# Rescheduling the gate SiLU, short convolution, mixed-tile loads and early output projection in the pipelined layer kernel

A Trainium2 kernel in raw Bass, reviewed for correctness before it was run.

## The reference

~~~python
import math
import jax, jax.numpy as jnp
from jax import lax
import numpy as np
D_MODEL = 1024
BATCH = 1
SEQ = 2048
DEPTH = 1
D_MIX = D_MODEL
CONV_WIDTH = D_MIX // 2
ATTN_WIDTH = D_MIX - CONV_WIDTH
HEAD_DIM = 64
N_ATTN_HEADS = ATTN_WIDTH // HEAD_DIM
CONV_K = 3
Q_BLOCK = 128
LN_EPS = 1e-5
DEEPNORM_ALPHA = (2.0 * DEPTH) ** 0.25
DEEPNORM_BETA = (8.0 * DEPTH) ** -0.25
PROJ_WIDTH = 4 * CONV_WIDTH + 4 * ATTN_WIDTH
kernel_name = "hymba_shortconv_stickbreaking_deepnorm"
def _layer_norm(y, gain, bias):
    y32 = y.astype(jnp.float32)
    mu = jnp.mean(y32, axis=-1, keepdims=True)
    var = jnp.mean(jnp.square(y32 - mu), axis=-1, keepdims=True)
    out = (y32 - mu) * lax.rsqrt(var + LN_EPS) * gain.astype(jnp.float32) + bias.astype(jnp.float32)
    return out.astype(y.dtype)
def _short_conv(b_gate, c_gate, h, conv_w):
    u = c_gate * h
    seq = u.shape[1]
    u_pad = jnp.pad(u, ((0, 0), (CONV_K - 1, 0), (0, 0)))
    y = conv_w[CONV_K - 1] * u_pad[:, CONV_K - 1:CONV_K - 1 + seq]
    for tap in range(CONV_K - 1):
        y = y + conv_w[tap] * u_pad[:, tap:tap + seq]
    return b_gate * y
def _stick_breaking_attention(q, k, v):
    bsz, seq, _ = q.shape
    out_dtype = v.dtype
    def heads(t):
        return t.reshape(bsz, seq, N_ATTN_HEADS, HEAD_DIM).transpose(0, 2, 1, 3).astype(jnp.float32)
    qh = heads(q) * (HEAD_DIM ** -0.5)
    kh, vh = heads(k), heads(v)
    n_blocks = seq // Q_BLOCK
    outs = []
    for blk in range(n_blocks):
        q0 = blk * Q_BLOCK
        kv_len = q0 + Q_BLOCK
        qb = qh[:, :, q0:kv_len]
        kb = kh[:, :, :kv_len]
        vb = vh[:, :, :kv_len]
        z = jnp.einsum('bhqd,bhkd->bhqk', qb, kb)
        t_pos = q0 + jnp.arange(Q_BLOCK)[:, None]
        s_pos = jnp.arange(kv_len)[None, :]
        strict = s_pos < t_pos
        neg_log_keep = jnp.where(strict, jax.nn.softplus(z), 0.0)
        after = lax.cumsum(neg_log_keep, axis=3, reverse=True) - neg_log_keep
        log_w = jax.nn.log_sigmoid(z) - after
        w = jnp.where(strict, jnp.exp(log_w), 0.0)
        outs.append(jnp.einsum('bhqk,bhkd->bhqd', w, vb))
    o = jnp.concatenate(outs, axis=2)
    return o.transpose(0, 2, 1, 3).reshape(bsz, seq, ATTN_WIDTH).astype(out_dtype)
def setup_inputs(seed: int = 0) -> dict:
    key = jax.random.key(seed)
    k_x, k_in, k_conv, k_out, k_g, k_b = jax.random.split(key, 6)
    x = jax.random.normal(k_x, (BATCH, SEQ, D_MODEL), jnp.float32)
    w_in = jax.random.normal(k_in, (DEPTH, D_MODEL, PROJ_WIDTH), jnp.float32) * (D_MODEL ** -0.5)
    conv_w = jax.random.normal(k_conv, (DEPTH, CONV_K, CONV_WIDTH), jnp.float32) * (CONV_K ** -0.5)
    w_out = jax.random.normal(k_out, (DEPTH, D_MIX, D_MODEL), jnp.float32) * (D_MIX ** -0.5) * DEEPNORM_BETA
    ln_gain = 1.0 + 0.05 * jax.random.normal(k_g, (DEPTH, D_MODEL), jnp.float32)
    ln_bias = 0.02 * jax.random.normal(k_b, (DEPTH, D_MODEL), jnp.float32)
    return {"x": x, "w_in": w_in, "conv_w": conv_w, "w_out": w_out,
            "ln_gain": ln_gain, "ln_bias": ln_bias}
def reference(x, w_in, conv_w, w_out, ln_gain, ln_bias):
    h_res = x
    for layer in range(DEPTH):
        proj = jnp.einsum('bsd,de->bse', h_res, w_in[layer])
        b_c, c_c, h_c, z_c, q, k, v, z_a = jnp.split(proj, 8, axis=-1)
        conv_out = jax.nn.silu(z_c) * _short_conv(b_c, c_c, h_c, conv_w[layer])
        attn_out = jax.nn.silu(z_a) * _stick_breaking_attention(q, k, v)
        mix = jnp.concatenate([conv_out, attn_out], axis=-1)
        sub = jnp.einsum('bse,ed->bsd', mix, w_out[layer])
        h_res = _layer_norm(DEEPNORM_ALPHA * h_res + sub, ln_gain[layer], ln_bias[layer])
    return h_res
_drawn_inputs = setup_inputs
def setup_inputs(seed=0):
    import zlib
    import numpy as np
    out = dict(_drawn_inputs(seed))
    spreads = {}
    factors = {'ln_bias': 2.702}
    for name, (base, spread) in spreads.items():
        noise = np.random.default_rng([zlib.crc32(name.encode()), seed]).standard_normal(out[name].shape)
        drawn = base * np.exp(spread * noise) if base else spread * noise
        out[name] = __import__('jax').numpy.asarray(drawn.astype(out[name].dtype))
    for name, factor in factors.items():
        out[name] = (out[name] * factor).astype(out[name].dtype)
    return out
~~~

## The kernel before

This version passed the check below.

Parts that the change does not touch are left out, as marked.

~~~python
import math
import concourse.bass as bass
from concourse import mybir
from contextlib import ExitStack
F32 = mybir.dt.float32
F16 = mybir.dt.float16
ALU = mybir.AluOpType
ACT = mybir.ActivationFunctionType
SEQ, D_MODEL, PROJ = 2048, 1024, 4096
CONV_W = ATTN_W = 512
HEAD_DIM = 64
CONV_K = 3
LN_EPS = 1e-5
ALPHA = 2.0 ** 0.25
PART = 128
DCH = D_MODEL // PART
QT = 512
NQT = SEQ // QT
SUB = QT // PART
NTB = SEQ // PART
PAIRS = ATTN_W // PART
CUT = 60000.0
ROOT = 8.0
X_SCALE, W_SCALE, P_SCALE = 16.0, 512.0, 1024.0
PROJ_SCALE = 1.0 / (X_SCALE * W_SCALE)
EXP_CLAMP = 40.0
TABLES = "natural_log_exp_and_others"
G_B, G_C, G_H, G_ZC, G_Q, G_K, G_V, G_ZA = range(8)
# ... lines 29 to 34 left out
BLOCKS = blocks_of_pair()
NB = len(BLOCKS)
SUMS_BEFORE = [sum(1 for _, b, _ in BLOCKS[:n] if b > 0) for n in range(NB + 1)]
SUMS = SUMS_BEFORE[NB]
TILE_END = {n: t for n, (t, b, _) in enumerate(BLOCKS) if b == 0}
UNITS_IN = [(G_Q, 0, 0), (G_K, 0, 1), (G_V, 0, 2)]
UNITS_IN += [(G_ZA, t, 3) for t in range(NQT)]
UNITS_IN += [(_g, t, _s) for t in reversed(range(NQT)) for _g, _s in ((G_C, 0), (G_H, 1), (G_B, 2), (G_ZC, 3))]
UNITS_NEXT = [(g, t, s) for t in (3, 2, 1) for g, s in ((G_Q, 0), (G_K, 1), (G_V, 2))]
UNITS_FIRST = UNITS_NEXT
N_FIRST, N_UNITS = len(UNITS_FIRST), len(UNITS_IN) + len(UNITS_NEXT)
G_OUT = 8
ROWS_EARLY = 2 * SUB
UNITS_OUT = [(G_OUT, r, h) for r in range(ROWS_EARLY) for h in range(2)]
PIECES = 6
STEP_COST, FIRST_COST, TAIL_COST = 350, 500, 250
LAST_UNIT_ZA, LAST_UNIT_ZC = 6, 22
FIRST_TAKEN = {5: [0], 7: [1], 10: [2], 12: [3], 14: [4], 15: [5, 6, 7, 8]}
UNIT_BEFORE_SCORES = 6
FIRST_OF_GROUP = {3: 0, 7: 1, 8: 2, 9: 3, 10: 4, 23: 5, 24: 6, 25: 7}
FREED_BY = {1: 0, 2: 1, 3: 2, 4: 6, 5: 19, 6: 20, 7: 21, 8: 22}
LAST_UNIT_UPPER = 14
STEPS_IN_LAST = (0, 18)
STEPS_OUT_LAST = ((20, 30), (31, 40))
def step_of_end(tile):
    return max(m for m, t in TILE_END.items() if t == tile)
def spread_over(pieces, first, last, steps):
    cost = [QT - BLOCKS[n][2] + STEP_COST if n < NB else TAIL_COST for n in range(first, last + 1)]
    if first == 0:
        cost[0] += FIRST_COST
    done, at = 0, 0
    for n in range(first, last + 1):
        done += cost[n - first]
        want = round(len(pieces) * done / sum(cost))
        while at < want:
            u, _ = pieces[at]
            if len(UNITS_IN) <= u and last == NB and first == 0:
                if n < step_of_end(UNITS_NEXT[u - len(UNITS_IN)][1]) + 1:
                    break
            steps[n].append(pieces[at])
            at += 1
    assert at == len(pieces)
# ... lines 77 to 88 left out
def layer_program(nc, x, x_blocks, w_blocks, conv_taps_in, w_out, ln_gain, ln_bias, out):
    mix_hi = nc.dram_tensor("mix_hi", [2 * PAIRS, PART, SEQ], F16, kind="Internal").ap()
    mix_lo = nc.dram_tensor("mix_lo", [2 * PAIRS, PART, SEQ], F16, kind="Internal").ap()
# ... lines 92 to 94 left out
    with ExitStack() as ctx:
        def sb(name, shape, dt):
            return ctx.enter_context(nc.sbuf_tensor(name, shape, dt))
        def sem(name):
            return ctx.enter_context(nc.semaphore(name))
# ... lines 100 to 136 left out
        w_scale = sb("w_scale", [PART, 1], F32)
        taps = sb("taps", [PART, PAIRS, CONV_K], F32)
        given = sb("given", [PART, 8], F32)
        stats = sb("stats", [PART, 2, 12], F32)
        mean_var = sb("mean_var", [PART, 2, 2], F32)
        log_var = sb("log_var", [PART, 2], F32)
        rstd = sb("rstd", [PART, 2], F32)
        arg = [ctx.enter_context(nc.psum_tensor(f"arg{i}", [PART, 2, QT], F32)) for i in range(2)]
        sums = ctx.enter_context(nc.psum_tensor("sums", [PART, QT], F32))
        o_acc = ctx.enter_context(nc.psum_tensor("o_acc", [PART, QT], F32))
        proj = [ctx.enter_context(nc.psum_tensor(f"proj{i}", [PART, QT], F32)) for i in range(2)]
        x_in = [buf[:, h * D_MODEL:(h + 1) * D_MODEL] for buf in (b_gate, z_conv, z_attn) for h in range(2)]
        NX = len(x_in)
        UPPER = SEQ - D_MODEL
        wo_hi, wo_lo = xt_hi[:, :, UPPER:SEQ], xt_lo[:, :, UPPER:SEQ]
        mx_hi, mx_lo = ([xt[:, :, i * QT:(i + 1) * QT] for i in range(2)] for xt in (xt_hi, xt_lo))
        rows = [buf[:, h * D_MODEL:(h + 1) * D_MODEL] for h in (1, 0) for buf in (b_gate, z_conv)]
        gain = u_conv[:, 0:D_MODEL]
        bias = u_conv[:, D_MODEL:2 * D_MODEL]
        NR = len(rows)
        consts_done = sem("consts_done")
        rows_done = sem("rows_done")
        taps_loaded = sem("taps_loaded")
        x_loaded = [sem(f"x_loaded{i}") for i in range(NX)]
        xh_done, xl_done = sem("xh_done"), sem("xl_done")
        w_loaded = [sem(f"w_loaded{i}") for i in range(2)]
        w_part = sem("w_part")
        w_ready = sem("w_ready")
        unit_done = sem("unit_done")
        proj_free = [sem(f"proj_free{i}") for i in range(2)]
        hi_done = sem("hi_done")
        z_ready = sem("z_ready")
# ... lines 169 to 194 left out
        PV_CREDIT, WTL_CREDIT, O_CREDIT, CML_CREDIT = 2, 1, 1, 2
        STORE_CREDIT = 32
        N_CONSTS, N_ROWS = 8 + 3, 10
        units_mid, steps_mid = schedule(False)
        units_last, steps_last = schedule(True)
        def plan(last):
            return (units_last, steps_last) if last else (units_mid, steps_mid)
        def unit_ends(last):
            _, steps = plan(last)
            ends = [[] for _ in range(NB + 1)]
            for n, mine in enumerate(steps):
                ends[n] += [u for u, i in mine if i == PIECES - 1]
            return ends
        def early_pieces(n, last):
            units, steps = plan(last)
            most = (len(steps[n]) + 1) // 2
            ended = [u for u, i in steps[n - 1] if i == PIECES - 1] if n >= 1 else []
            if any(u in (LAST_UNIT_ZA, LAST_UNIT_ZC) or (last and u == LAST_UNIT_UPPER) for u in ended):
                most = len(steps[n])
            for k, (u, _) in enumerate(steps[n][:most]):
                if not last and u >= len(UNITS_IN) and step_of_end(units[u][1]) + 1 == n:
                    return k
            return most
        def early_ends(n, last):
            mine = plan(last)[1][n]
            return [u for u, i in mine[:early_pieces(n, last)] if i == PIECES - 1] if n < NB else []
        def late_ends(n, last):
            return [u for u in unit_ends(last)[n] if u not in early_ends(n, last)]
        def end_of(last, unit):
            return next(n for n, us in enumerate(unit_ends(last)) if unit in us)
        def split_steps(last):
            out = [[] for _ in range(NB + 1)]
            for j, unit in FREED_BY.items():
                if not last or j <= 4:
                    out[end_of(last, unit)].append(j)
            return out
        def h_unit(tile):
            return UNITS_IN.index((G_H, tile, 1))
        def conv_events(n, last):
            first = end_of(last, LAST_UNIT_ZC) + 1
            starts = [first + 2 * k for k in range(NQT)]
            if last:
                upper = end_of(last, LAST_UNIT_UPPER) + 1
                starts = [upper, max(upper + 2, end_of(last, h_unit(1)) + 1), first, first + 1]
            out = []
            for k, at in enumerate(starts):
                if min(at, NB) == n:
                    out.append(("start", k))
                if min(at + 1, NB) == n:
                    out.append(("finish", k))
            return sorted(out, key=lambda e: (e[1], e[0] == "finish"))
        def out_weights_at(n, last):
            if not last:
                return []
            first = end_of(last, LAST_UNIT_UPPER) + 1
            return [c for c in range(DCH) if first + c == n]
        def rows_at(n, last):
            return [units_last[u][1] for u in unit_ends(last)[n] if u >= len(UNITS_IN) and units_last[u][2] == 1] \
                if last and 0 <= n <= NB else []
        def taken_count(p, u):
            return p * (N_UNITS // 2) + ((N_FIRST + u) // 2 + 1)
        IN_UNITS_DONE = N_FIRST + N_UNITS * (PAIRS - 1) + len(UNITS_IN)
        GROUPS = [G_ZA, G_C, G_H, G_B, G_ZC, G_Q, G_K, G_V, G_ZA, G_C]
        def row_of(r):
            return (NQT - 1 - r // SUB) * SUB + r % SUB
        def load_mixed(eng, m):
            t, i = NQT - 1 - m, m % 2
            eng.wait_ge(unit_done, IN_UNITS_DONE + (0 if m < 2 else 2 * SUB * (m - 1)))
            if m == 3:
                eng.wait_ge(mx_later, 32)
            stored = STORE_CREDIT + 32 * (NQT * (PAIRS - 1) + m + 1)
            eng.wait_ge(om_stored, stored)
            eng.wait_ge(cm_stored, stored)
            for src, dst in ((mix_hi, mx_hi[i]), (mix_lo, mx_lo[i])):
                eng.dma_start(dst, src.rearrange("c p t -> p c t")[:, :, t * QT:(t + 1) * QT])\
                    .then_inc(mx_loaded[i] if m < 2 else mx_later, 16)
        def load_row(eng, r, i):
            eng.dma_start(rows[i], x_rows[row_of(r)]).then_inc(row_loaded[i], 16)
        def load_group(sp_eng, g_index, slot, group, pair):
            sp_eng.dma_start(w_raw[:, slot, :, :].rearrange("p c m -> p (c m)"), w_blocks[group, pair])\
                .then_inc(w_loaded[slot], 16)
        @block.sync
        def _(eng):
# ... lines 278 to 294 left out
            def pair_stores(p, last):
                splits = split_steps(last)
                for n in range(NB + 1):
# ... lines 298 to 309 left out
                    if n - 1 in TILE_END:
                        t = TILE_END[n - 1]
                        k = NQT - 1 - t
                        eng.wait_ge(oml_done, p * NQT + (k + 1))
                        eng.dma_start(mix_hi[p + PAIRS, :, t * QT:(t + 1) * QT], om_hi[:, :]).then_inc(om_stored, 16)
                        eng.dma_start(mix_lo[p + PAIRS, :, t * QT:(t + 1) * QT], om_lo[:, :]).then_inc(om_stored, 16)
                    for c in out_weights_at(n, last):
                        if c == 0:
                            eng.wait_ge(w_ready, 3 + 8 * (PAIRS - 1) + 5)
                            load_out_weights(eng, 0)
                            load_out_weights(eng, 1)
                        if c + 2 < DCH:
                            eng.wait_ge(wol_done, c + 1)
                            load_out_weights(eng, c + 2)
                    if last and ("finish", 1) in conv_events(n, last):
                        eng.wait_ge(cm_stored, STORE_CREDIT + 32 * (NQT * (PAIRS - 1) + 2))
                        load_row(eng, 0, 0)
                        load_row(eng, 1, 1)
                    if last and ("finish", NQT - 1) in conv_events(n, last):
                        eng.wait_ge(cm_stored, STORE_CREDIT + 32 * NQT * PAIRS)
                        load_row(eng, 2, 2)
                        load_row(eng, 3, 3)
                        for name, dst in ((ln_gain, gain), (ln_bias, bias)):
                            eng.dma_start(dst, name[0:1, :].broadcast_to([PART, D_MODEL])).then_inc(affine_loaded, 16)
                    for m in range(NQT):
                        finish = next(s for s in range(NB + 1) if ("finish", m) in conv_events(s, last))
                        if last and n == max(finish, step_of_end(NQT - 1 - m) + 1, end_of(last, LAST_UNIT_ZC) + 1):
                            load_mixed(eng, m)
                    for r in rows_at(n - 1, last):
                        store_row(eng, r)
            def load_out_weights(eng, c):
                eng.dma_start(w_raw[:, c % 2, :, :].rearrange("p c m -> p (c m)"), wo_rows[c])\
                    .then_inc(wo_loaded[c % 2], 16)
            def store_row(eng, r):
                eng.wait_ge(row_done, r + 1)
                eng.dma_start(out_rows[row_of(r)], rows[r % NR]).then_inc(row_stored[r % NR], 16)
                if r >= 1 and r - 1 + NR < NTB:
                    eng.wait_ge(row_stored[(r - 1) % NR], 16 * ((r - 1) // NR + 1))
                    load_row(eng, r - 1 + NR, (r - 1) % NR)
            for p in range(PAIRS):
                pair_stores(p, p == PAIRS - 1)
            for r in rows_at(NB, True):
                store_row(eng, r)
            for r in range(ROWS_EARLY, NTB):
                store_row(eng, r)
            for i in range(NR):
                eng.wait_ge(row_stored[i], 16 * (NTB // NR))
        @block.tensor
        def _(pe):
            mm = nc.tensor.matmul
            def unit_products(unit):
                group, t, slot = unit
                prods = []
                if group == G_OUT:
                    r, half = t, slot
                    i, tok = r // SUB, slice(r % SUB * PART, (r % SUB + 1) * PART)
                    for c in range(DCH):
                        for a, b in ((mx_hi, wo_hi), (mx_hi, wo_lo), (mx_lo, wo_hi)):
                            prods.append((slice(0, QT), a[i][:, c, tok], b[:, c, half * QT:(half + 1) * QT],
                                          c == 0 and a is mx_hi and b is wo_hi,
# ... lines 370 to 386 left out
            def unit_piece(p, index, unit, piece, wait_weights):
# ... lines 388 to 390 left out
                if piece == 0:
                    if wait_weights is not None:
                        pe.wait_ge(w_ready, wait_weights)
                    if unit[0] == G_OUT and unit[2] == 0 and unit[1] % SUB == 0:
                        pe.wait_ge(wol_done, DCH)
                        pe.wait_ge(mx_loaded[unit[1] // SUB], 32)
                    uses = (N_FIRST + index) // 2
                    if index >= 0 or uses > 0:
                        pe.wait_ge(proj_free[bank], p * (N_UNITS // 2) + uses)
                for cols, lhs, rhs, start, stop in prods[piece * size:(piece + 1) * size]:
                    last = mm(proj[bank][:, cols], lhs, rhs, start=start, stop=stop)
                if piece == PIECES - 1:
                    last.then_inc(unit_done, 1)
            def pair_products(p, last, first_scores=False):
                units, steps = plan(last)
# ... lines 406 to 410 left out
                def scores(n):
# ... lines 412 to 414 left out
                    if t == NQT - 1 and b % SUB == SUB - 1:
                        for bank in range(2):
                            units_before = 3 * (NQT - b // SUB) + N_UNITS * (n // NB)
                            pe.wait_ge(proj_free[bank], p * (N_UNITS // 2) + (units_before + 1 - bank) // 2)
                    keys = slice(b * PART, (b + 1) * PART)
                    cols = slice(t * QT + c0, (t + 1) * QT)
# ... lines 421 to 487 left out
            for i, unit in enumerate(UNITS_FIRST):
                if i % 3 == 0:
                    pe.wait_ge(xl_done, (i // 3 + 1) * SUB)
                    pe.wait_ge(xh_done, (i // 3 + 1) * SUB)
                for piece in range(PIECES):
                    unit_piece(0, i - N_FIRST, unit, piece, i + 1 if i < 3 else None)
                if i == UNIT_BEFORE_SCORES:
                    pair_products(0, False, first_scores=True)
            pe.wait_ge(xl_done, NTB)
            pe.wait_ge(xh_done, NTB)
            with pe.Fori(0, PAIRS - 1) as p:
                pair_products(p, False)
            pair_products(PAIRS - 1, True)
            with pe.Fori(0, 2) as tile:
                pe.wait_ge(mx_later, tile * 32 + 32)
                for s in range(SUB):
                    pe.wait_ge(row_summed, tile * (2 * SUB) + 2 * (s - 2 + 1 + 2))
                    for half in range(2):
                        for c in range(DCH):
                            for m, (a, b) in enumerate(((xt_hi, wo_hi), (xt_hi, wo_lo), (xt_lo, wo_hi))):
                                last = mm(arg[s % 2][:, half, :], a[:, c, bass.ds(tile * QT + s * PART, PART)],
                                          b[:, c, half * QT:(half + 1) * QT],
                                          start=(c == 0 and m == 0), stop=(c == DCH - 1 and m == 2))
                        last.then_inc(sub_ready, 1)
        def high_place(unit):
            group, t, _ = unit
            tok = slice(t * QT, (t + 1) * QT)
            if group == G_V:
                return (v_hi[:, t * SUB:(t + 1) * SUB, :].rearrange("p s c -> p (s c)"),
                        v_lo[:, t * SUB:(t + 1) * SUB, :].rearrange("p s c -> p (s c)"))
            return (q_hi[:, tok], q_lo[:, tok]) if group == G_Q else (k_hi[:, tok], k_lo[:, tok])
        def first_hi(act, i):
            act.wait_ge(unit_done, i + 1)
            nc.scalar.activation(high_place(UNITS_FIRST[i])[0], proj[i % 2][:, :], ACT.Copy, scale=PROJ_SCALE)\
                .then_inc(hi_done, 1)
        def hi_count(u):
            return u + 1 if u < 3 else 3 + (u - len(UNITS_IN)) + 1
        def take_unit(act, p, u, unit):
            group, t, _ = unit
            bank = (N_FIRST + u) % 2
            tok = slice(t * QT, (t + 1) * QT)
            if group in (G_H, G_OUT):
                return
            act.wait_ge(unit_done, p * N_UNITS + (N_FIRST + u + 1))
            if group in (G_Q, G_K, G_V):
                nc.scalar.activation(high_place(unit)[0], proj[bank][:, :], ACT.Copy, scale=PROJ_SCALE)\
                    .then_inc(hi_done, 1)
                return
            dst = {G_ZA: z_attn[:, tok], G_B: b_gate[:, tok], G_ZC: z_conv[:, tok],
                   G_C: u_conv[:, CONV_K - 1 + t * QT:CONV_K - 1 + (t + 1) * QT]}[group]
            nc.scalar.activation(dst, proj[bank][:, :], ACT.Copy, scale=PROJ_SCALE).then_inc(proj_free[bank], 1)
        def gate_silu(act, p, u, unit, last):
            group = unit[0]
            bank = (N_FIRST + u) % 2
            halves = last and group == G_ZC
            if u in (LAST_UNIT_ZA, LAST_UNIT_ZC) or (halves and u == LAST_UNIT_UPPER):
                gate = z_attn if group == G_ZA else z_conv
                part = slice(0, SEQ) if not halves else slice(UPPER, SEQ) if u == LAST_UNIT_UPPER else slice(0, UPPER)
                for bk, back in ((bank, 0), (1 - bank, 1)):
                    act.wait_ge(proj_free[bk], taken_count(p, u - back))
                nc.scalar.activation(gate[:, part], gate[:, part], ACT.Silu).then_inc(silu_done, 1)
                nc.scalar.preload_act_table_set(TABLES)
        @block.scalar
        def _(act):
            act.wait_ge(consts_done, N_CONSTS)
            nc.scalar.preload_act_table_set(TABLES)
            def deviation(act, i, count):
                act.wait_ge(var_done, count)
                nc.scalar.activation(log_var[:, i % 2:i % 2 + 1], mean_var[:, i % 2, 1:2], ACT.Ln,
                                     bias=eps[:, :], scale=1.0 / W_SCALE ** 2).then_inc(log_done, 1)
                act.wait_ge(log_done, count)
                nc.scalar.activation(rstd[:, i % 2:i % 2 + 1], log_var[:, i % 2:i % 2 + 1], ACT.Exp,
                                     scale=-0.5).then_inc(rstd_done, 1)
            def pair_activations(p, last, first_blocks=False):
                units, _ = plan(last)
                def softplus_terms(n):
                    e = sp[:, n % 2, :, BLOCKS[n % NB][2]:QT]
# ... lines 565 to 578 left out
                for n in range(NB + 1):
                    more = n < NB and (not last or n + 2 < NB)
                    if n < NB:
                        c0 = BLOCKS[n][2]
                        act.wait_ge(arg_ready, p * NB + (n + 1))
                        act.wait_ge(wtl_done, p * NB + (n + WTL_CREDIT))
                        nc.scalar.activation(wt[:, :, c0:QT], arg[n % 2][:, :, c0:QT], ACT.Exp,
                                             bias=p_bias[:, :], scale=1.0 / ROOT).then_inc(wt_done, 1)
                        if not last or n + 1 < NB:
                            softplus_high(n + 1)
                        act.wait_ge(wt_done, p * NB + (n + 1))
                        act.wait_ge(pv_done, p * NB + (n - 2 + 1 + PV_CREDIT))
                        nc.scalar.activation(wt_hi[:, n % 2, :, c0:QT], wt[:, :, c0:QT], ACT.Copy)\
                            .then_inc(wth_done, 1)
                    for u in early_ends(n, last):
                        take_unit(act, p, u, units[u])
                        gate_silu(act, p, u, units[u], last)
                    if more:
                        softplus_terms(n + 2)
                    for u in late_ends(n, last):
                        take_unit(act, p, u, units[u])
                    for u in late_ends(n, last):
                        gate_silu(act, p, u, units[u], last)
                    for c in out_weights_at(n, last):
                        act.wait_ge(wo_loaded[c % 2], 16 * (c // 2 + 1))
                        if c == 0:
                            act.wait_ge(unit_done, N_FIRST + N_UNITS * (PAIRS - 1) + LAST_UNIT_UPPER + 1)
                        nc.scalar.activation(wo_hi[:, c, :], w_raw[:, c % 2, :, :].rearrange("p c m -> p (c m)"),
                                             ACT.Copy, scale=W_SCALE).then_inc(woh_done, 1)
                    for r in rows_at(n - 1, last):
                        deviation(act, r % NR, r + 1)
            for k in range(NTB):
                act.wait_ge(x_loaded[k % NX], 16 * (k // NX + 1))
                blk = NTB - 1 - k
                nc.scalar.activation(xt_hi[:, :, blk * PART:(blk + 1) * PART],
                                     x_in[k % NX].rearrange("p (c t) -> p c t", t=PART),
                                     ACT.Copy, scale=X_SCALE).then_inc(xh_done, 1)
                for i in FIRST_TAKEN.get(k, []):
                    first_hi(act, i)
                    if i == UNIT_BEFORE_SCORES:
                        pair_activations(0, False, first_blocks=True)
            with act.Fori(0, PAIRS - 1) as p:
                pair_activations(p, False)
            pair_activations(PAIRS - 1, True)
            for r in rows_at(NB, True):
                deviation(act, r % NR, r + 1)
            with act.Fori(0, 2) as tile:
                for s in range(SUB):
                    deviation(act, s, tile * SUB + (ROWS_EARLY + s + 1))
        def first_low(dve, i):
            dve.wait_ge(hi_done, i + 1)
            hi, lo = high_place(UNITS_FIRST[i])
            nc.vector.scalar_tensor_tensor(out=lo, in0=proj[i % 2][:, :], scalar=PROJ_SCALE, in1=hi, op0=ALU.mult,
                                           op1=ALU.subtract).then_inc(proj_free[i % 2], 1)
        @block.vector
        def _(dve):
# ... lines 635 to 647 left out
            dve.wait_ge(rows_done, N_ROWS)
            def half_statistics(i, half):
                nc.vector.bn_stats(stats[:, i % 2, 6 * half:6 * half + 6], rows[i][:, half * QT:(half + 1) * QT])\
                    .then_inc(stats_done, 1)
            def mean_and_variance(i, count):
                dve.wait_ge(stats_done, count(2))
                nc.vector.memset(given[:, 0:1], 0.0)
                nc.vector.bn_aggr(mean_var[:, i % 2, :], stats[:, i % 2, :]).then_inc(var_done, 1)
            def normalise(i, before):
                dve.wait_ge(var_done, before(1) + 1)
                dve.wait_ge(rstd_done, before(1) + 1)
                stt(out=rows[i], in0=rows[i], scalar=mean_var[:, i % 2, 0:1], in1=gain,
                    op0=ALU.subtract, op1=ALU.mult).then_inc(norm_step, 1)
                dve.wait_ge(norm_step, before(1) + 1)
                stt(out=rows[i], in0=rows[i], scalar=rstd[:, i % 2:i % 2 + 1], in1=bias,
                    op0=ALU.mult, op1=ALU.add).then_inc(row_done, 1)
            def pair_vectors(p, last, first_blocks=False):
# ... lines 665 to 670 left out
                def softplus_guard(n):
                    c0 = BLOCKS[n % NB][2]
                    dve.wait_ge(ln_done, p * NB + (n + 1))
                    stt(out=sp[:, n % 2, :, c0:QT], in0=arg[n % 2][:, :, c0:QT], scalar=1.0 / ROOT,
                        in1=sp[:, n % 2, :, c0:QT], op0=ALU.mult, op1=ALU.max).then_inc(sp_done, 1)
                def softplus_low(n):
                    c0 = BLOCKS[n % NB][2]
# ... lines 678 to 690 left out
                def take(u):
                    group, t, _ = units[u]
                    bank = (N_FIRST + u) % 2
                    if group == G_H:
                        dve.wait_ge(unit_done, p * N_UNITS + (N_FIRST + u + 1))
                        dve.wait_ge(proj_free[1 - bank], taken_count(p, u - 1))
                        at = u_conv[:, CONV_K - 1 + t * QT:CONV_K - 1 + (t + 1) * QT]
                        stt(out=at, in0=proj[bank][:, :], scalar=PROJ_SCALE, in1=at, op0=ALU.mult, op1=ALU.mult)\
                            .then_inc(proj_free[bank], 1)
                    elif group == G_OUT:
                        r, half = units[u][1:]
                        cols = slice(half * QT, (half + 1) * QT)
                        dve.wait_ge(unit_done, p * N_UNITS + (N_FIRST + u + 1))
                        if half == 0:
                            dve.wait_ge(row_loaded[r % NR], 16 * (r // NR + 1))
                        stt(out=rows[r % NR][:, cols], in0=rows[r % NR][:, cols], scalar=ALPHA * W_SCALE,
                            in1=proj[bank][:, :], op0=ALU.mult, op1=ALU.add).then_inc(proj_free[bank], 1)
                        dve.wait_ge(proj_free[bank], taken_count(p, u))
                        half_statistics(r % NR, half)
                        if half == 1:
                            mean_and_variance(r % NR, lambda per: per * (r + 1))
                    elif group in (G_Q, G_K, G_V):
                        dve.wait_ge(hi_done, p * 12 + (9 + hi_count(u)))
                        hi, lo = high_place(units[u])
                        stt(out=lo, in0=proj[bank][:, :], scalar=PROJ_SCALE, in1=hi, op0=ALU.mult,
                            op1=ALU.subtract).then_inc(proj_free[bank], 1)
                def conv_taps(t):
                    near = h_unit(max(0, NQT - 2 - t))
                    dve.wait_ge(proj_free[(N_FIRST + near) % 2], taken_count(p, near))
                    dve.wait_ge(cml_done, p * NQT + (t - 1 + CML_CREDIT))
                    y = y_conv[:, t % 2, :]
# ... lines 722 to 732 left out
                def take_output(t):
# ... lines 734 to 736 left out
                    if k == 0:
                        dve.wait_ge(silu_done, p * 2 + 1)
                    dve.wait_ge(om_stored, p * (32 * NQT) + (32 * k + STORE_CREDIT))
                    stt(out=o_gated[:, :], in0=o_acc[:, :], scalar=1.0 / P_SCALE,
                        in1=z_attn[:, t * QT:(t + 1) * QT], op0=ALU.mult, op1=ALU.mult).then_inc(o_taken, 1)
                    dve.wait_ge(o_taken, p * NQT + (k + 1 + O_CREDIT))
                    nc.vector.tensor_copy(om_hi[:, :], o_gated[:, :]).then_inc(omh_done, 1)
# ... lines 744 to 749 left out
                for n in range(NB + 1):
# ... lines 751 to 761 left out
                    if n - 1 in TILE_END:
                        take_output(TILE_END[n - 1])
                    for u in late_ends(n, last):
                        take(u)
                    for what, t in conv_events(n, last):
                        (conv_taps if what == "start" else conv_high)(t)
                    for c in out_weights_at(n, last):
                        dve.wait_ge(woh_done, c + 1)
                        stt(out=wo_lo[:, c, :], in0=w_raw[:, c % 2, :, :].rearrange("p c m -> p (c m)"),
                            scalar=W_SCALE, in1=wo_hi[:, c, :], op0=ALU.mult, op1=ALU.subtract).then_inc(wol_done, 1)
                    if 0 in rows_at(n - 1, last):
                        dve.wait_ge(affine_loaded, 32)
                        nc.vector.tensor_scalar(gain, gain, 1.0 / W_SCALE, None, ALU.mult).then_inc(gain_scaled, 1)
                        dve.wait_ge(gain_scaled, 1)
                    for r in rows_at(n - 1, last):
                        normalise(r % NR, lambda per, r=r: per * r)
            for k in range(NTB):
                dve.wait_ge(xh_done, k + 1)
                blk = NTB - 1 - k
                cols = slice(blk * PART, (blk + 1) * PART)
                stt(out=xt_lo[:, :, cols], in0=x_in[k % NX].rearrange("p (c t) -> p c t", t=PART),
                    scalar=X_SCALE, in1=xt_hi[:, :, cols], op0=ALU.mult, op1=ALU.subtract).then_inc(xl_done, 1)
                for i in FIRST_TAKEN.get(k, []):
                    first_low(dve, i)
                    if i == UNIT_BEFORE_SCORES:
                        pair_vectors(0, False, first_blocks=True)
            dve.wait_ge(taps_loaded, 16)
            with dve.Fori(0, PAIRS - 1) as p:
                pair_vectors(p, False)
            pair_vectors(PAIRS - 1, True)
            for r in rows_at(NB, True):
                normalise(r % NR, lambda per, r=r: per * r)
            with dve.Fori(0, 2) as tile:
                for s in range(SUB):
                    dve.wait_ge(row_loaded[s], tile * 16 + 16 * (ROWS_EARLY // NR + 1))
                    for half in range(2):
                        cols = slice(half * QT, (half + 1) * QT)
                        dve.wait_ge(sub_ready, tile * (2 * SUB) + (2 * s + half + 1))
                        stt(out=rows[s][:, cols], in0=rows[s][:, cols], scalar=ALPHA * W_SCALE,
                            in1=arg[s % 2][:, half, :], op0=ALU.mult, op1=ALU.add).then_inc(row_summed, 1)
                        dve.wait_ge(row_summed, tile * (2 * SUB) + (2 * s + half + 1 + 4))
                        half_statistics(s, half)
                    mean_and_variance(s, lambda per: tile * (SUB * per) + per * (ROWS_EARLY + s + 1))
                    normalise(s, lambda per: tile * (SUB * per) + per * (ROWS_EARLY + s))
        @block.gpsimd
        def _(pool):
# ... lines 808 to 815 left out
            for dst, value in fills:
                nc.gpsimd.memset(dst, value).then_inc(consts_done, 1)
            pool.wait_ge(consts_done, len(fills))
            for dst in (tri, future):
                nc.gpsimd.affine_select(out=dst[:, :], in_=dst[:, :], compare_op=ALU.is_ge, fill=0.0, **below)\
                    .then_inc(consts_done, 1)
            for dst, value in ((root_id, ROOT),):
                nc.gpsimd.affine_select(out=dst[:, :], in_=dst[:, :], compare_op=ALU.not_equal, fill=value, **below)\
                    .then_inc(consts_done, 1)
            def split_weights(slot, raw, loaded, ready_before):
                pool.wait_ge(w_loaded[raw], loaded)
                flat = lambda a: a.rearrange("p c m -> p (c m)")
                w = flat(w_raw[:, raw, :, :])
# ... lines 829 to 836 left out
            def pair_pool(p, last):
                splits = split_steps(last)
                for n in range(NB + 1):
# ... lines 840 to 844 left out
                    for j in splits[n]:
                        g = 3 + j
                        unit = FREED_BY[j]
                        pool.wait_ge(unit_done, p * N_UNITS + (N_FIRST + unit + 1))
                        split_weights(g % 4, g % 2, p * 64 + 16 * (g // 2 + 1), p * 16 + 2 * (g + 1))
                    for what, t in conv_events(n, last):
                        tok = slice((NQT - 1 - t) * QT, (NQT - t) * QT)
                        if what == "start":
                            pool.wait_ge(silu_done, p * 2 + (3 if last and t >= 2 else 2))
                            nc.gpsimd.tensor_tensor(b_gate[:, tok], b_gate[:, tok], z_conv[:, tok], ALU.mult)\
                                .then_inc(gates_done, 1)
# ... lines 856 to 871 left out
_OUT = ((1, SEQ, D_MODEL), "float32")
def kernel(**inputs):
# ... lines 874 to 887 left out
    for name, laid in laid_out.items():
        a = _np.ascontiguousarray(laid)
        arrays[f"in_{name}_dram"] = a
        args.append(nc.dram_tensor(f"in_{name}_dram", a.shape, _mybir.dt.from_np(a.dtype), kind="ExternalInput").ap())
    shape, dtype = _OUT
    args.append(nc.dram_tensor("out_0_dram", shape, _mybir.dt.from_np(_np.dtype(dtype)), kind="ExternalOutput").ap())
# ... lines 894 to 897 left out
~~~

## The change

The change smooths the ScalarE and PE timeline around the SiLU table switches and starts the output projection sooner in the last pair. SiLU calls get their own step (`silu_step`), and in the middle pairs the conv gate's SiLU moves to step 31, with the four convolution tiles on consecutive steps behind it. The two mixed-activation buffers swap places, so the first mixed tile reuses the token range whose projections finish earlier and can load before every input unit is done. Output rows then begin at step 19 instead of 20, and normalisation waits for the step after the last convolution event.

~~~diff
--- before.py
+++ after.py
@@ -53,10 +53,12 @@
 UNIT_BEFORE_SCORES = 6
 FIRST_OF_GROUP = {3: 0, 7: 1, 8: 2, 9: 3, 10: 4, 23: 5, 24: 6, 25: 7}
 FREED_BY = {1: 0, 2: 1, 3: 2, 4: 6, 5: 19, 6: 20, 7: 21, 8: 22}
 LAST_UNIT_UPPER = 14
+LAST_UNIT_SECOND = 18
+ZC_SILU_STEP = 31
 STEPS_IN_LAST = (0, 18)
-STEPS_OUT_LAST = ((20, 30), (31, 40))
+STEPS_OUT_LAST = ((19, 30), (31, 40))
 def step_of_end(tile):
     return max(m for m, t in TILE_END.items() if t == tile)
 def spread_over(pieces, first, last, steps):
     cost = [QT - BLOCKS[n][2] + STEP_COST if n < NB else TAIL_COST for n in range(first, last + 1)]
@@ -148,9 +150,9 @@
         x_in = [buf[:, h * D_MODEL:(h + 1) * D_MODEL] for buf in (b_gate, z_conv, z_attn) for h in range(2)]
         NX = len(x_in)
         UPPER = SEQ - D_MODEL
         wo_hi, wo_lo = xt_hi[:, :, UPPER:SEQ], xt_lo[:, :, UPPER:SEQ]
-        mx_hi, mx_lo = ([xt[:, :, i * QT:(i + 1) * QT] for i in range(2)] for xt in (xt_hi, xt_lo))
+        mx_hi, mx_lo = ([xt[:, :, i * QT:(i + 1) * QT] for i in (1, 0)] for xt in (xt_hi, xt_lo))
         rows = [buf[:, h * D_MODEL:(h + 1) * D_MODEL] for h in (1, 0) for buf in (b_gate, z_conv)]
         gain = u_conv[:, 0:D_MODEL]
         bias = u_conv[:, D_MODEL:2 * D_MODEL]
         NR = len(rows)
@@ -204,13 +206,16 @@
             ends = [[] for _ in range(NB + 1)]
             for n, mine in enumerate(steps):
                 ends[n] += [u for u, i in mine if i == PIECES - 1]
             return ends
+        def silu_units(last):
+            return (LAST_UNIT_ZA, LAST_UNIT_UPPER, LAST_UNIT_ZC) if last else (LAST_UNIT_ZA, LAST_UNIT_ZC)
+        def silu_step(u, last):
+            return max(end_of(last, u) + 1, ZC_SILU_STEP if u == LAST_UNIT_ZC and not last else 0)
         def early_pieces(n, last):
             units, steps = plan(last)
             most = (len(steps[n]) + 1) // 2
-            ended = [u for u, i in steps[n - 1] if i == PIECES - 1] if n >= 1 else []
-            if any(u in (LAST_UNIT_ZA, LAST_UNIT_ZC) or (last and u == LAST_UNIT_UPPER) for u in ended):
+            if any(silu_step(u, last) == n - 1 for u in silu_units(last)):
                 most = len(steps[n])
             for k, (u, _) in enumerate(steps[n][:most]):
                 if not last and u >= len(UNITS_IN) and step_of_end(units[u][1]) + 1 == n:
                     return k
@@ -230,13 +235,13 @@
             return out
         def h_unit(tile):
             return UNITS_IN.index((G_H, tile, 1))
         def conv_events(n, last):
-            first = end_of(last, LAST_UNIT_ZC) + 1
-            starts = [first + 2 * k for k in range(NQT)]
+            first = silu_step(LAST_UNIT_ZC, last) + 1
+            starts = [first + k for k in range(NQT)]
             if last:
-                upper = end_of(last, LAST_UNIT_UPPER) + 1
-                starts = [upper, max(upper + 2, end_of(last, h_unit(1)) + 1), first, first + 1]
+                upper = silu_step(LAST_UNIT_UPPER, last) + 1
+                starts = [upper, max(upper + 1, end_of(last, h_unit(1)) + 1), first, first + 1]
             out = []
             for k, at in enumerate(starts):
                 if min(at, NB) == n:
                     out.append(("start", k))
@@ -250,17 +255,20 @@
             return [c for c in range(DCH) if first + c == n]
         def rows_at(n, last):
             return [units_last[u][1] for u in unit_ends(last)[n] if u >= len(UNITS_IN) and units_last[u][2] == 1] \
                 if last and 0 <= n <= NB else []
+        def normalised_at(n, last):
+            loaded = max(m for m in range(NB + 1) if conv_events(m, True)) + 1
+            return [r for m in range(n) for r in rows_at(m, last) if max(m + 1, loaded) == n]
         def taken_count(p, u):
             return p * (N_UNITS // 2) + ((N_FIRST + u) // 2 + 1)
-        IN_UNITS_DONE = N_FIRST + N_UNITS * (PAIRS - 1) + len(UNITS_IN)
         GROUPS = [G_ZA, G_C, G_H, G_B, G_ZC, G_Q, G_K, G_V, G_ZA, G_C]
         def row_of(r):
             return (NQT - 1 - r // SUB) * SUB + r % SUB
         def load_mixed(eng, m):
             t, i = NQT - 1 - m, m % 2
-            eng.wait_ge(unit_done, IN_UNITS_DONE + (0 if m < 2 else 2 * SUB * (m - 1)))
+            before = (LAST_UNIT_SECOND + 1, LAST_UNIT_ZC + 1, len(UNITS_IN) + 2 * SUB, len(UNITS_IN) + 4 * SUB)
+            eng.wait_ge(unit_done, N_FIRST + N_UNITS * (PAIRS - 1) + before[m])
             if m == 3:
                 eng.wait_ge(mx_later, 32)
             stored = STORE_CREDIT + 32 * (NQT * (PAIRS - 1) + m + 1)
             eng.wait_ge(om_stored, stored)
@@ -332,11 +340,11 @@
                         for name, dst in ((ln_gain, gain), (ln_bias, bias)):
                             eng.dma_start(dst, name[0:1, :].broadcast_to([PART, D_MODEL])).then_inc(affine_loaded, 16)
                     for m in range(NQT):
                         finish = next(s for s in range(NB + 1) if ("finish", m) in conv_events(s, last))
-                        if last and n == max(finish, step_of_end(NQT - 1 - m) + 1, end_of(last, LAST_UNIT_ZC) + 1):
+                        if last and n == max(finish, step_of_end(NQT - 1 - m) + 1, end_of(last, LAST_UNIT_SECOND if m == 0 else LAST_UNIT_ZC) + 1):
                             load_mixed(eng, m)
-                    for r in rows_at(n - 1, last):
+                    for r in normalised_at(n, last):
                         store_row(eng, r)
             def load_out_weights(eng, c):
                 eng.dma_start(w_raw[:, c % 2, :, :].rearrange("p c m -> p (c m)"), wo_rows[c])\
                     .then_inc(wo_loaded[c % 2], 16)
@@ -347,9 +355,9 @@
                     eng.wait_ge(row_stored[(r - 1) % NR], 16 * ((r - 1) // NR + 1))
                     load_row(eng, r - 1 + NR, (r - 1) % NR)
             for p in range(PAIRS):
                 pair_stores(p, p == PAIRS - 1)
-            for r in rows_at(NB, True):
+            for r in normalised_at(NB + 1, True):
                 store_row(eng, r)
             for r in range(ROWS_EARLY, NTB):
                 store_row(eng, r)
             for i in range(NR):
@@ -504,9 +512,9 @@
                     pe.wait_ge(row_summed, tile * (2 * SUB) + 2 * (s - 2 + 1 + 2))
                     for half in range(2):
                         for c in range(DCH):
                             for m, (a, b) in enumerate(((xt_hi, wo_hi), (xt_hi, wo_lo), (xt_lo, wo_hi))):
-                                last = mm(arg[s % 2][:, half, :], a[:, c, bass.ds(tile * QT + s * PART, PART)],
+                                last = mm(arg[s % 2][:, half, :], a[:, c, bass.ds(tile * -QT + (QT + s * PART), PART)],
                                           b[:, c, half * QT:(half + 1) * QT],
                                           start=(c == 0 and m == 0), stop=(c == DCH - 1 and m == 2))
                         last.then_inc(sub_ready, 1)
         def high_place(unit):
@@ -539,15 +547,14 @@
         def gate_silu(act, p, u, unit, last):
             group = unit[0]
             bank = (N_FIRST + u) % 2
             halves = last and group == G_ZC
-            if u in (LAST_UNIT_ZA, LAST_UNIT_ZC) or (halves and u == LAST_UNIT_UPPER):
-                gate = z_attn if group == G_ZA else z_conv
-                part = slice(0, SEQ) if not halves else slice(UPPER, SEQ) if u == LAST_UNIT_UPPER else slice(0, UPPER)
-                for bk, back in ((bank, 0), (1 - bank, 1)):
-                    act.wait_ge(proj_free[bk], taken_count(p, u - back))
-                nc.scalar.activation(gate[:, part], gate[:, part], ACT.Silu).then_inc(silu_done, 1)
-                nc.scalar.preload_act_table_set(TABLES)
+            gate = z_attn if group == G_ZA else z_conv
+            part = slice(0, SEQ) if not halves else slice(UPPER, SEQ) if u == LAST_UNIT_UPPER else slice(0, UPPER)
+            for bk, back in ((bank, 0), (1 - bank, 1)):
+                act.wait_ge(proj_free[bk], taken_count(p, u - back))
+            nc.scalar.activation(gate[:, part], gate[:, part], ACT.Silu).then_inc(silu_done, 1)
+            nc.scalar.preload_act_table_set(TABLES)
         @block.scalar
         def _(act):
             act.wait_ge(consts_done, N_CONSTS)
             nc.scalar.preload_act_table_set(TABLES)
@@ -591,22 +598,22 @@
                         nc.scalar.activation(wt_hi[:, n % 2, :, c0:QT], wt[:, :, c0:QT], ACT.Copy)\
                             .then_inc(wth_done, 1)
                     for u in early_ends(n, last):
                         take_unit(act, p, u, units[u])
-                        gate_silu(act, p, u, units[u], last)
+                    for u in silu_units(last):
+                        if silu_step(u, last) == n:
+                            gate_silu(act, p, u, units[u], last)
                     if more:
                         softplus_terms(n + 2)
                     for u in late_ends(n, last):
                         take_unit(act, p, u, units[u])
-                    for u in late_ends(n, last):
-                        gate_silu(act, p, u, units[u], last)
                     for c in out_weights_at(n, last):
                         act.wait_ge(wo_loaded[c % 2], 16 * (c // 2 + 1))
                         if c == 0:
                             act.wait_ge(unit_done, N_FIRST + N_UNITS * (PAIRS - 1) + LAST_UNIT_UPPER + 1)
                         nc.scalar.activation(wo_hi[:, c, :], w_raw[:, c % 2, :, :].rearrange("p c m -> p (c m)"),
                                              ACT.Copy, scale=W_SCALE).then_inc(woh_done, 1)
-                    for r in rows_at(n - 1, last):
+                    for r in normalised_at(n, last):
                         deviation(act, r % NR, r + 1)
             for k in range(NTB):
                 act.wait_ge(x_loaded[k % NX], 16 * (k // NX + 1))
                 blk = NTB - 1 - k
@@ -619,9 +626,9 @@
                         pair_activations(0, False, first_blocks=True)
             with act.Fori(0, PAIRS - 1) as p:
                 pair_activations(p, False)
             pair_activations(PAIRS - 1, True)
-            for r in rows_at(NB, True):
+            for r in normalised_at(NB + 1, True):
                 deviation(act, r % NR, r + 1)
             with act.Fori(0, 2) as tile:
                 for s in range(SUB):
                     deviation(act, s, tile * SUB + (ROWS_EARLY + s + 1))
@@ -768,13 +775,13 @@
                     for c in out_weights_at(n, last):
                         dve.wait_ge(woh_done, c + 1)
                         stt(out=wo_lo[:, c, :], in0=w_raw[:, c % 2, :, :].rearrange("p c m -> p (c m)"),
                             scalar=W_SCALE, in1=wo_hi[:, c, :], op0=ALU.mult, op1=ALU.subtract).then_inc(wol_done, 1)
-                    if 0 in rows_at(n - 1, last):
+                    if 0 in normalised_at(n, last):
                         dve.wait_ge(affine_loaded, 32)
                         nc.vector.tensor_scalar(gain, gain, 1.0 / W_SCALE, None, ALU.mult).then_inc(gain_scaled, 1)
                         dve.wait_ge(gain_scaled, 1)
-                    for r in rows_at(n - 1, last):
+                    for r in normalised_at(n, last):
                         normalise(r % NR, lambda per, r=r: per * r)
             for k in range(NTB):
                 dve.wait_ge(xh_done, k + 1)
                 blk = NTB - 1 - k
@@ -788,9 +795,9 @@
             dve.wait_ge(taps_loaded, 16)
             with dve.Fori(0, PAIRS - 1) as p:
                 pair_vectors(p, False)
             pair_vectors(PAIRS - 1, True)
-            for r in rows_at(NB, True):
+            for r in normalised_at(NB + 1, True):
                 normalise(r % NR, lambda per, r=r: per * r)
             with dve.Fori(0, 2) as tile:
                 for s in range(SUB):
                     dve.wait_ge(row_loaded[s], tile * 16 + 16 * (ROWS_EARLY // NR + 1))
~~~

## The check

The check is the build for the chip, then a run in the instruction-level simulator with its race detector on. The run must end, and the outputs must be finite and agree with the reference within bounds. The ways it can end:

A. it passes
B. a data race: two accesses to the same memory (SBUF, PSUM or DRAM) that nothing orders, a PSUM bank conflict among them
C. a semaphore race: a wait that different increments can meet, or an increment or clear that is not ordered with a wait and can change what the wait sees
D. deadlock or hang: instructions wait on each other for ever, whether the build finds the cycle, the simulator stops, or the run times out
E. NaN or inf turns up in an output or on the way
F. wrong values: finite, but they differ from the reference by more than the check allows
G. a read of memory that was never written or still holds another tile's data, or an access out of bounds
H. the build refuses the kernel: no space, an operand or instruction that the hardware rules do not allow, or a check of the builder such as low-precision accumulation
I. the chip stops the program with an error

## The review, before the run

The step tables come first, because every engine derives its waits from them. `NB` is 40 and tiles end at steps 15, 27, 35 and 39. The hidden `schedule` is assumed to spread the 138 input pieces over `STEPS_IN_LAST`. A full block costs 862, and diagonal blocks cost 478, 606, 734 and 862. In the last pair, unit 6 then ends at step 5, unit 14 at 11, unit 18 at 14 and unit 22 at 18.

**Checked and found safe**
- SiLU order: the last pair runs it at steps 6, 12 and 19, each after the unit's `take_unit`. The counts `p * 2 + 1`, `+ 2`, `+ 3` still match VectorE's wait (`+ 1`) and the pool's (`+ 2`, `+ 3`). Both `proj_free` waits in `gate_silu` name units 5/6, 13/14 or 21/22, all taken by ScalarE itself.
- Middle pairs: unit 22 ends at step 27, SiLU runs at 31, and convolution starts at 32 to 35 and finishes at 33 to 36. The next pair rewrites `u_conv`, `b_gate` and `z_conv` several steps later. Consecutive starts already occurred in the old last pair, and `cml_done` guards `y_conv`.
- Last-pair convolution: starts 13, 14, 20, 21; finishes 14, 15, 21, 22. Tile 2's start still follows H of tile 1, which ends at step 13.
- Mixed buffers: `mx_hi[0]` is now tokens 512–1023, last read by unit 18, and `before[0]` is 19 units. `mx_hi[1]` waits for all 23. Reuse waits for 8 and 16 output units, as before.
- Final loop: `tile * -QT + (QT + s * PART)` gives 512 and then 0, matching loads 2 and 3. The negative multiplier on a loop register is a small build risk.
- Rows: `normalised_at` gives steps 23, 25, 28, 31, 34, 36, 38, and 41 for row 7, which the trailing loops handle. All three engines use the same list. Row reloads precede their uses, and `mean_var` and `rstd` slots are consumed before reuse.

**Least trusted: `STEPS_OUT_LAST = ((19, 30), (31, 40))` against `out_weights_at`**

The first range now has 48 pieces over cost 9576. Step 19 gets round(4.32) = 4 pieces of unit 23. No SiLU step equals 18, so `early_pieces(19, True)` is (4+1)//2 = 2. Piece 0 of row 0 is therefore early, and it executes `pe.wait_ge(wol_done, DCH)`, which needs all eight weight chunks.

`out_weights_at` is unchanged: `first = end_of(last, LAST_UNIT_UPPER) + 1` is 12, so chunk c is converted at step 12 + c and chunk 7 at step 19. The old start of 20 was exactly one step later.

The order inside step 19 then decides the outcome:
- The eighth `wol_done` comes from VectorE near the end of its step 19, after `dve.wait_ge(woh_done, c + 1)` with c = 7.
- The eighth `woh_done` comes from ScalarE near the end of its step 19, after `softplus_terms(n + 2)`, meaning block 21.
- Block 21's softplus needs PE's `scores(21)`. These reuse `arg[21 % 2]`, so PE can issue them only after the exp of block 19 in the same step.
- Early pieces appear to fill the gap before those scores. ScalarE takes early units before `softplus_terms(n + 2)`, and a step after a SiLU makes all its pieces early. PE's per-step order is not shown, so this is an inference.

With that order, PE waits for VectorE, VectorE for ScalarE, and ScalarE for scores queued behind PE's own wait. No other engine can supply the missing count. The Trainium skill's "Debugging Trainium Hangs" page lists such an unsatisfiable set of waits as a usual cause of kernel hangs.

The other half of that wait, `mx_loaded[0]`, is fine: sync issues the load at step 16. If PE issued `scores(n + 2)` before the early pieces, the cycle would vanish and the version would probably pass.

Chances: A 10%, B 5%, C 3%, D 73%, E 1%, F 3%, G 1%, H 3%, I 1%.

Forecast: D

## The result

The version deadlocked.

~~~text
DeadlockException: Deadlock detected!
simulate(): machine quiescent with 17 timeline(s) still parked — deadlock:
  core 0 I-256: parked on SemWait { wait: SyncWait { sync_type: semaphore, id: 145, ant_name: Some("cml_done"), wait_mode: sem_ge_imm, wait_value: Some(17), wait_reg: None }, receive_overhead_ns: 0 }
  core 0 I-4369: parked on SemWait { wait: SyncWait { sync_type: semaphore, id: 150, ant_name: Some("wol_done"), wait_mode: sem_ge_imm, wait_value: Some(8), wait_reg: None }, receive_overhead_ns: 12 }
  core 0 I-6841: parked on SemWait { wait: SyncWait { sync_type: semaphore, id: 120, ant_name: Some("min_done"), wait_mode: sem_ge_imm, wait_value: Some(142), wait_reg: None }, receive_overhead_ns: 8 }
  core 0 I-6843: parked on DeviceAcquire { device: Engine { engine: Activation, component: WAIT_STAGE }, role: OTHER, parts: DeviceParts { mask: 65535, mode: 0 } }
  core 0 I-6845: parked on DeviceAcquire { device: Engine { engine: Activation, component: WAIT_STAGE }, role: OTHER, parts: DeviceParts { mask: 65535, mode: 0 } }
  core 0 I-6847: parked on DeviceAcquire { device: Engine { engine: Activation, component: WAIT_STAGE }, role: OTHER, parts: DeviceParts { mask: 65535, mode: 0 } }
  core 0 I-8217: parked on SemWait { wait: SyncWait { sync_type: semaphore, id: 119, ant_name: Some("z_ready"), wait_mode: sem_ge_imm, wait_value: Some(142), wait_reg: None }, receive_overhead_ns: 7 }
  core 0 I-8219: parked on DeviceAcquire { device: Engine { engine: DVE, component: WAIT_STAGE }, role: OTHER, parts: DeviceParts { mask: 65535, mode: 0 } }
  core 0 I-8221: parked on DeviceAcquire { device: Engine { engine: DVE, component: WAIT_STAGE }, role: OTHER, parts: DeviceParts { mask: 65535, mode: 0 } }
  core 0 I-8223: parked on DeviceAcquire { device: Engine { engine: DVE, component: WAIT_STAGE }, role: OTHER, parts: DeviceParts { mask: 65535, mode: 0 } }
  core 0 I-8225: parked on DeviceAcquire { device: Engine { engine: DVE, component: WAIT_STAGE }, role: OTHER, parts: DeviceParts { mask: 65535, mode: 0 } }
  core 0 I-8227: parked on DeviceAcquire { device: Engine { engine: DVE, component: WAIT_STAGE }, role: OTHER, parts: DeviceParts { mask: 65535, mode: 0 } }
  core 0 I-8229: parked on DeviceAcquire { device: Engine { engine: DVE, component: WAIT_STAGE }, role: OTHER, parts: DeviceParts { mask: 65535, mode: 0 } }
  core 0 I-8231: parked on DeviceAcquire { device: Engine { engine: DVE, component: WAIT_STAGE }, role: OTHER, parts: DeviceParts { mask: 65535, mode: 0 } }
[cut]
~~~

## The repair

A later version passed the same check. Against the failing version:

~~~diff
--- before.py
+++ after.py
@@ -246,19 +246,19 @@
                 if min(at, NB) == n:
                     out.append(("start", k))
                 if min(at + 1, NB) == n:
                     out.append(("finish", k))
             return sorted(out, key=lambda e: (e[1], e[0] == "finish"))
         def out_weights_at(n, last):
             if not last:
                 return []
             first = end_of(last, LAST_UNIT_UPPER) + 1
-            return [c for c in range(DCH) if first + c == n]
+            return [c for c in range(DCH) if min(first + c, STEPS_IN_LAST[1]) == n]
         def rows_at(n, last):
             return [units_last[u][1] for u in unit_ends(last)[n] if u >= len(UNITS_IN) and units_last[u][2] == 1] \
                 if last and 0 <= n <= NB else []
         def normalised_at(n, last):
             loaded = max(m for m in range(NB + 1) if conv_events(m, True)) + 1
             return [r for m in range(n) for r in rows_at(m, last) if max(m + 1, loaded) == n]
         def taken_count(p, u):
             return p * (N_UNITS // 2) + ((N_FIRST + u) // 2 + 1)
         GROUPS = [G_ZA, G_C, G_H, G_B, G_ZC, G_Q, G_K, G_V, G_ZA, G_C]
~~~

## Why

**The fault.** The change moves the first output-projection step from 20 to 19: `STEPS_OUT_LAST = ((19, 30), (31, 40))`. It leaves the placement of the output-weight split alone: `return [c for c in range(DCH) if first + c == n]`.

By the printed costs, with 138 input pieces over steps 0 to 18, unit 14 (`LAST_UNIT_UPPER`) ends at step 11. So `first` is 12, chunk 7 is split at step 19, and nothing splits it earlier. Before the change the first output piece came at step 20, one step after that.

At step 19 about 4 of 48 pieces are due, and `early_pieces(19, True)` gives 2. Row 0's piece 0 is one of them. It starts with `pe.wait_ge(wol_done, DCH)`, a wait for all eight chunks.

**The order in step 19 of the last pair**
- PE: the early piece, and `scores(21)` behind it. The lines with this order, and the one that raises `z_ready`, are left out; the parked waits fit this order.
- VectorE: the wait for block 21's scores, and further on `for c in out_weights_at(n, last)`, whose chunk 7 gives the eighth `wol_done`.
- ScalarE: `softplus_terms(n + 2)` for block 21, and after it the conversion of chunk 7 that gives the eighth `woh_done`.

**The message.** The block counts visible in the code have the form `p * NB + (n + 1)`. With p = 3 and n = 21 that is 120 + 22 = 142.
- A timeline is parked on `wol_done` at 8. PE is the only engine shown that waits for that count.
- A timeline is parked on `z_ready` at 142, with DVE wait-stage entries listed after it.
- A timeline is parked on `min_done` at 142, with Activation wait-stage entries listed after it.

So PE, the waiter, stands at the early piece, with block 21's scores behind it. VectorE, the holder of the eighth `wol_done`, waits for those scores before it reaches chunk 7. That closes a cycle of two engines. ScalarE hangs on `min_done`, most likely raised by VectorE, and so never converts chunk 7 either.

The `cml_done` wait for 17 fits a downstream victim. With a credit of 2 and 12 tiles from earlier pairs, 17 is the third convolution tile of the last pair, which finishes at step 21.

**The repair.** `min(first + c, STEPS_IN_LAST[1]) == n` caps the split at step 18. Chunks 0 to 5 stay at steps 12 to 17, and chunks 6 and 7 both fall in step 18. Of the scores, the work of step 18 needs none after block 20's, which PE issues before step 19. All eight counts can therefore arrive while PE waits. This takes the backward edge out of the graph, so it is a cure; the wait itself is unchanged.

The loads still fit. Sync issues chunk 7's load at step 17, after `eng.wait_ge(wol_done, c + 1)` with c = 5. The repair is this one line. It leaves the SiLU move, the swapped mixed buffers, the negative tile stride and `normalised_at` as they were, so none of them hangs the kernel by itself.

**Not settled.** `schedule` and PE's step body are left out, so the piece counts rest on the printed helpers. `pe.wait_ge(mx_loaded[unit[1] // SUB], 32)` comes after the wait that hung, so the failing run did not exercise it. Starting the output at step 20 again, or making step 19's output pieces late, should also break the cycle (not run).

## On a chip

It would hang on a chip too: PE and VectorE each wait for a count that only an instruction behind the other's blocked wait can supply. This rests on the code, and on the Trainium skill's "Debugging Trainium Hangs" page, which lists unsatisfiable dependencies or semaphore waits as a cause of kernel hangs; no chip run is shown.

## The review in hindsight

The review was right in letter and in cause. The deciding step was comparing two tables of which the change had shifted only one: "chunk c is converted at step 12 + c and chunk 7 at step 19", set against "Piece 0 of row 0 is therefore early". It marked PE's order within a step as an inference, and the parked waits bear that inference out.

One link differs. The review wrote "PE waits for VectorE, VectorE for ScalarE, and ScalarE for scores queued behind PE's own wait". In the run VectorE never reached its eighth `woh_done` wait. It was parked on `z_ready` at 142, directly on PE, so two engines suffice for the cycle. ScalarE was parked on `min_done`, one link further out.

Calling `mx_loaded[0]` fine was reasoning that the failing run did not test.

## What to carry to other kernels

When work is moved to an earlier step of a hand-scheduled pipeline, list every count its first instruction waits for and find the step in which the last of those counts is produced. Above all where both fall in the same step, or the producer's step is the later one, place waiter and producer in each engine's code order: if the producer stands behind work that needs the waiter's engine to move past that wait, the kernel hangs. Step tables kept in separate constants and functions need this comparison each time one of them shifts, even by a single step.
